# A change to a kernel

A Trainium2 kernel in Tile. Each change is traced through the code before it is run; then its result is given, and at the end why.

## The inputs

From the reference program:

~~~python
D_MODEL = 1024
BATCH = 1
SEQ = 512
DEPTH = 1
CHUNK = 64
MAX_STREAM_CHUNKS = 64
POOL_WINDOWS = (2, 4, 8, 16)
POOL_GROUPS = len(POOL_WINDOWS)
D_POOL = D_MODEL // 2
POOL_GW = D_POOL // POOL_GROUPS
D_CONV = D_MODEL // 2
CONV_WIDTH = 31
N_HEADS = 8
QK_NOPE = 64
QK_ROPE = 32
V_HEAD = 64
Q_LORA = 384
KV_LORA = 256
ROPE_THETA = 10000.0
Q_BLOCK = 128
N_BRANCH = 3
OFF_CONV = D_POOL
OFF_Q = OFF_CONV + 2 * D_CONV
OFF_KV = OFF_Q + Q_LORA
OFF_KR = OFF_KV + KV_LORA
OFF_GATE = OFF_KR + QK_ROPE
D_IN = OFF_GATE + N_BRANCH * D_MODEL
IN_SPLITS = (OFF_CONV, OFF_Q, OFF_KV, OFF_KR, OFF_GATE)
N_EXPERTS = 16
N_GROUPS = 4
EXPERTS_PER_GROUP = N_EXPERTS // N_GROUPS
TOPK_GROUPS = 1
TOP_K = 2
D_EXPERT = 512
MOE_BLOCK = 128
D_PLE = 256
DEEPNORM_ALPHA = (2 * DEPTH) ** 0.25
DEEPNORM_BETA = (8 * DEPTH) ** -0.25
LN_EPS = 1e-5
RMS_EPS = 1e-6
kernel_name = 'hybrid_pool_conv_mla_moe_deepnorm'
~~~

The reference program's inputs, by name, type and shape:

~~~text
x: float32 [1, 512, 1024]
p: float32 [1, 1, 512, 256]
positions: int32 [1, 512]
ln_in_g: float32 [1024]
ln_in_b: float32 [1024]
w_in: float32 [1, 1024, 5280]
b_gate: float32 [1, 3, 1024]
pool_w: float32 [1, 4, 128, 128]
pool_scale: float32 [1, 512]
pool_proj: float32 [1, 512, 1024]
conv_dw: float32 [1, 31, 512]
conv_b: float32 [1, 512]
conv_ln_g: float32 [1, 512]
conv_ln_b: float32 [1, 512]
conv_proj: float32 [1, 512, 1024]
q_norm_g: float32 [1, 384]
w_uq: float32 [1, 384, 768]
kv_norm_g: float32 [1, 256]
w_ukv: float32 [1, 256, 1024]
mla_proj: float32 [1, 512, 1024]
w_out: float32 [1, 1024, 1024]
ln1_g: float32 [1, 1024]
ln1_b: float32 [1, 1024]
w_router: float32 [1024, 16]
router_bias: float32 [16]
exp_w_up: float32 [1, 16, 1024, 1024]
exp_w_down: float32 [1, 16, 512, 1024]
ple_proj: float32 [1, 256, 1024]
ple_gate: float32 [1, 1024, 1024]
ln2_g: float32 [1, 1024]
ln2_b: float32 [1, 1024]
~~~

## The kernel

This version passes the check below. Parts that the changes do not touch are left out, as marked.

~~~python
import itertools
import math
from contextlib import ExitStack
import concourse.bass as bass
import concourse.tile as tile
from concourse import mybir
from concourse._compat import with_exitstack
from concourse.masks import make_identity
F32 = mybir.dt.float32
F32R = mybir.dt.float32r
BF = mybir.dt.bfloat16
I32 = mybir.dt.int32
AF = mybir.ActivationFunctionType
OP = mybir.AluOpType
AX = mybir.AxisListType
PSUM = bass.MemoryType.PSUM
DRAM = bass.MemoryType.DRAM
P = 128
T = 512
D = 1024
KD = D // P
NT = T // P
NH = 8
E = 16
F = 512
CW = 31
ALPHA = 2.0 ** 0.25
LN_EPS = 1e-5
RMS_EPS = 1e-6
OFF_CONV = 512
OFF_Q = 1536
OFF_GATE = 2208
D_IN = 5280
SCALE = 96 ** -0.5
NEG = -1e30
PLO = (0, 240, 502, 764, 1024)
NU = 12
NV = 11
NR = 8
NS = 6
NX = 3
PLE_AT = (1, 3)
NR3 = 7
def sl(i, n=P):
    return slice(i * n, (i + 1) * n)
@with_exitstack
def trunk_kernel(ctx: ExitStack, tc: tile.TileContext, a, out, dbg=None):
    nc = tc.nc
    dbg = dbg or {}
    def pool(stack, name, side="left", **kw):
        return stack.enter_context(tc.tile_pool(name=name, bufs=1, side=side, reuse_waits="tile", **kw))
    const = pool(ctx, "const")
    small = pool(ctx, "small")
    ring = pool(ctx, "ring")
    psum = pool(ctx, "psum", space=PSUM)
    dram = pool(ctx, "dram", space=DRAM)
    mix, mrg, late, late2 = ExitStack(), ExitStack(), ExitStack(), ExitStack()
    pers = pool(ctx, "pers")
    gen = pool(mix, "gen")
    right = pool(mrg, "right", side="right")
    h_d = dram.tile([T, D], F32, name="h_d")
    h1_d = dram.tile([T, D], F32, name="h1_d")
    mg_d = dram.tile([D, T], F32, name="mg_d")
    th_d = dram.tile([D, T], F32, name="th_d")
    acc_d = dram.tile([T + P, D], F32, name="acc_d")
    def unit(name, shape, dt=F32R):
        return gen.tile([P] + list(shape), dt, name=name, tag="u", bufs=NU)
    def punit(name, shape, dt=F32R):
        return pers.tile([P] + list(shape), dt, name=name, tag="v", bufs=NV)
    def runit(name, shape, dt=F32R):
        return right.tile([P] + list(shape), dt, name=name, tag="r", bufs=NR)
    def wide(name, n=T, dt=F32):
        return gen.tile([P, n], dt, name=name, tag="s", bufs=NS)
    def keep2k(name, n=T, dt=F32):
        return gen.tile([P, n], dt, name=name, tag="zc", bufs=6)
    def tiny(name, n, bufs=3, dt=F32):
        return small.tile([P, n], dt, name=name, bufs=bufs)
    def acc(name):
        return psum.tile([P, 512], F32, name=name, tag="acc", bufs=4)
    def trp(name, dt=F32):
        return psum.tile([P, 512], dt, name=name, tag="tr", bufs=2)
    def rows(v, i0, n):
        return bass.AP(tensor=v.tensor, offset=v.offset + i0 * P, ap=[[P, n], [1, P]])
    def bcast(v, off, n):
        return bass.AP(tensor=v.tensor, offset=v.offset + off, ap=[[0, P], [1, n]])
    def tok(v, tt, n, w):
        return bass.AP(tensor=v.tensor, offset=v.offset + tt * P * w, ap=[[w, P], [1, n]])
    def wsrc(v, off, ld, nk, ncol):
        return bass.AP(tensor=v.tensor, offset=v.offset + off, ap=[[ld, P], [P * ld, nk], [1, ncol]])
    def split(raw, hi, lo, scale=None):
        if scale is None:
            nc.scalar.activation(hi, raw, AF.Copy)
            nc.vector.tensor_tensor(out=lo, in0=raw, in1=hi.bitcast(F32), op=OP.subtract)
        else:
            nc.scalar.activation(hi, raw, AF.Copy, scale=scale)
            nc.vector.scalar_tensor_tensor(out=lo, in0=raw, scalar=scale, in1=hi.bitcast(F32),
                                           op0=OP.mult, op1=OP.subtract)
    def mm3(o, lhs, rhs, first, last):
        nc.tensor.matmul(o, lhs[0], rhs[0], start=first, stop=False)
        nc.tensor.matmul(o, lhs[0], rhs[1], start=False, stop=False)
        nc.tensor.matmul(o, lhs[1], rhs[0], start=False, stop=last)
    ALL = slice(None)
    def pair(hl, *idx):
        return hl[0][idx], hl[1][idx]
    chunks = []
    ready = {}
    def want(key, name, off, ld, nk, ncol, alloc=None, gains=None):
        chunks.append((key, name, off, ld, nk, ncol, alloc, gains))
    def ring_hl(nk, ncol):
        return [ring.tile([P, nk, ncol], F32R, name=n, tag=n, bufs=3) for n in ("whi", "wlo")]
    raws = []
    raw_limit = [0]
    emitted = [0]
    def raw_tile(key, shape):
        if key[0] in ("wo", "pg", "pp"):
            return punit("raw", shape, F32)
        return gen.tile([P] + shape, F32, name="raw", tag="raw", bufs=3)
    def emit_raw():
        key, name, off, ld, nk, ncol = chunks[len(raws)][:6]
        if key[:2] == ("pg", 0):
            raw = punit("raw", [nk, E + ncol], F32)
            nc.sync.dma_start(raw[:, :, :E], wsrc(a["w_router"], key[2] * 4 * P * E, E, nk, E))
            nc.sync.dma_start(raw[:, :, E:], wsrc(a[name], off, ld, nk, ncol))
        else:
            raw = raw_tile(key, [nk, ncol])
            nc.sync.dma_start(raw, wsrc(a[name], off, ld, nk, ncol))
        raws.append(raw)
    def emit_chunk():
        i = emitted[0]
        emitted[0] += 1
        key, alloc, gains = chunks[i][0], chunks[i][6], chunks[i][7]
        while len(raws) <= i:
            emit_raw()
        raw = raws[i]
        nk, ncol = raw.shape[1:]
        hl = (alloc or ring_hl)(nk, ncol)
        if gains is None:
            split(raw, hl[0], hl[1])
        else:
            for k in range(nk):
                split(raw[:, k, :], hl[0][:, k, :], hl[1][:, k, :], vcol(*gains[k]))
        ready[key] = hl
    def take(key, ahead=2):
        i = next(i for i, c in enumerate(chunks) if c[0] == key)
        while emitted[0] < min(i + 1 + ahead, len(chunks)):
            emit_chunk()
        while len(raws) < min(i + 4, raw_limit[0]):
            emit_raw()
        return ready.pop(key)
    def junk(n):
        return gen.tile([P, D], BF, name="jk", tag="fa", bufs=1)[:, :n]
# ... lines 152 to 165 left out
    def layer_norm(x, g, b):
        nm, rs = layer_stats(x, D)
        nc.vector.scalar_tensor_tensor(out=x, in0=x, scalar=nm, in1=g, op0=OP.add, op1=OP.mult)
        nc.vector.scalar_tensor_tensor(out=x, in0=x, scalar=rs, in1=b, op0=OP.mult, op1=OP.add)
    def load_gb(g, b, alloc):
        r = []
        for n, v in (("lng", g), ("lnb", b)):
            t = alloc(n, [D], F32)
            nc.sync.dma_start(t, bcast(v, 0, D))
            r.append(t)
        return r
    def dump(name, tt, src):
        if name in dbg:
            nc.gpsimd.dma_start(dbg[name][sl(tt), :], src)
    xt = []
    def load_x(tt):
        x = punit("xt", [D], F32)
        nc.sync.dma_start(x, tok(a["x"], tt, D, D))
        xt.append(x)
    load_x(0)
    gb_in = load_gb(a["ln_in_g"], a["ln_in_b"], punit)
    for tt in range(1, NT):
        load_x(tt)
    ident = const.tile([P, P], F32, name="ident")
    make_identity(nc, ident)
    mhalf = const.tile([P, 8], F32, name="mhalf")
    nc.vector.memset(mhalf, -0.5)
    vr = gen.tile([64, P], F32, name="vr", tag="s", bufs=NS)
# ... lines 194 to 201 left out
    dwr = gen.tile([32, 512], F32, name="dwr", tag="s", bufs=NS)
    nc.scalar.dma_start(dwr[:CW, :], bass.AP(tensor=a["conv_dw"].tensor, offset=a["conv_dw"].offset,
                                              ap=[[512, CW], [1, 512]]))
    pos_i = small.tile([P, NT], I32, name="pos_i", bufs=1)
    nc.scalar.dma_start(pos_i, bass.AP(tensor=a["positions"].tensor, offset=a["positions"].offset,
                                       ap=[[1, P], [P, NT]]))
    for m in range(4):
        want(("ca", m), "w_in", OFF_CONV + P * m, D_IN, KD, P)
        want(("cg", m), "w_in", OFF_CONV + 512 + P * m, D_IN, KD, P)
    for q in range(4):
        want(("lq", q), "w_in", OFF_Q + 2 * q * P * D_IN, D_IN, 2, 384,
             alloc=lambda nk, nc_: [punit(f"wlq{s}", [nk, nc_]) for s in range(2)])
    for q in range(3):
        want(("lk", q), "w_in", OFF_Q + 384 + 3 * q * P * D_IN, D_IN, min(3, KD - 3 * q), 288,
             alloc=lambda nk, nc_: [runit(f"wlk{s}", [nk, nc_]) for s in range(2)])
    for m in range(4):
        want(("pu", m), "w_in", P * m, D_IN, KD, P)
    def want_qkv(hf):
        want(("uq", hf, 0), "w_uq", 384 * hf, 768, 2, 384, gains=[("q_norm_g", 0), ("q_norm_g", 1)])
        want(("uq", hf, 1), "w_uq", 384 * hf + 2 * P * 768, 768, 1, 384, gains=[("q_norm_g", 2)])
        want(("ukv", hf), "w_ukv", 512 * hf, D, 2, 512, gains=[("kv_norm_g", 0), ("kv_norm_g", 1)])
    def want_gates(br, proj):
        for m in range(KD):
            want(("gl", br, m), "w_in", OFF_GATE + br * D + P * m, D_IN, KD, P)
            if proj and m % 2 == 0:
                want(("pj", br, m // 2), proj, P * m, D, 4, 256)
# ... lines 228 to 232 left out
    want_gates(2, "mla_proj")
    for m in range(0, KD, 2):
        want(("pj", 1, m // 2), "conv_proj", P * m, D, 4, 256)
    for n in range(2):
        for q in range(4):
            want(("wo", n, q), "w_out", 2 * q * P * D + 512 * n, D, 2, 512,
                 alloc=(lambda nk, nc_: [res.tile([P, nk, nc_], F32R, name=f"wres{s}", bufs=1) for s in range(2)])
                 if (n, q) == (1, 3) else None)
    for q in range(4):
        if q == 2:
# ... lines 243 to 246 left out
    def new_T(name, alloc):
        return [[alloc(f"{name}{s}{q}", [2, T]) for q in range(KD // 2)] for s in range(2)]
    def kT_of(hl, k, cols):
        return hl[0][k // 2][:, k % 2, cols], hl[1][k // 2][:, k % 2, cols]
    def transpose_split(src, tt, hl):
        for q in range(4):
            pp = trp("tp")
            for k in range(2):
                nc.tensor.transpose(pp[:, sl(k)], src[:, sl(2 * q + k)], ident)
            split(pp[:, :256].rearrange("p (k c) -> p k c", k=2), hl[0][q][:, :, sl(tt)], hl[1][q][:, :, sl(tt)])
    hT = new_T("hT", unit)
    for tt in range(NT):
# ... lines 259 to 262 left out
    def w_in_tile(o, w, cols=ALL):
        for k in range(KD):
            mm3(o[:, cols], pair(w, ALL, k, ALL), kT_of(hT, k, cols), k == 0, k == KD - 1)
    vec = const.tile([P, nvec], F32, name="vec")
    pv = trp("pv")
    nc.tensor.transpose(pv[:, :nvec], vr[:nvec, :], ident[:nvec, :nvec])
    nc.vector.tensor_copy(vec, pv[:, :nvec])
    vhalf = const.tile([P, nvec], F32, name="vhalf")
    nc.vector.tensor_scalar(vhalf, vec, 0.5, None, op0=OP.mult)
    dw = const.tile([P, 4, 32], F32, name="dw")
# ... lines 273 to 277 left out
    def vcol(name, i, half=False):
        c = vo[name] + i
        return (vhalf if half else vec)[:, c:c + 1]
    zs = [keep2k(f"z{m}", CW - 1 + T) for m in range(4)]
    for z in zs:
# ... lines 283 to 289 left out
    def conv_tile(key):
        if key in first:
            return first[key][0]
        ps = acc("c1")
        w_in_tile(ps, take(key))
        return ps
    for m in range(4):
        pa = conv_tile(("ca", m))
        pg = conv_tile(("cg", m))
        th = wide("th")
        nc.scalar.activation(th, pg, AF.Tanh, scale=0.5)
        nc.vector.scalar_tensor_tensor(out=zs[m][:, CW - 1:], in0=th, scalar=1.0, in1=pa, op0=OP.add, op1=OP.mult)
    cvs = [None] * 4
    def taps():
        for m0 in (0, 2):
            for i in range(CW):
                for m in (m0, m0 + 1):
                    z = zs[m]
                    if i == 0:
                        cvs[m] = keep2k(f"cv{m}")
                        nc.vector.tensor_scalar(cvs[m], z[:, 0:T], dw[:, m, 0:1], vcol("conv_b", m),
                                                op0=OP.mult, op1=OP.add)
                    else:
                        nc.vector.scalar_tensor_tensor(out=cvs[m], in0=z[:, i:i + T], scalar=dw[:, m, i:i + 1],
                                                       in1=cvs[m], op0=OP.mult, op1=OP.add)
                    yield
    tap_it = taps()
    def tap(n):
        for _ in range(n):
            next(tap_it, None)
    def conv_norm():
        nrm = []
        for tt in range(NT):
# ... lines 323 to 327 left out
            nc.vector.tensor_tensor(out=nb, in0=nm, in1=rs, op=OP.mult)
            n = wide("cnrm")
            nc.scalar.activation(n, pp, AF.Identity, scale=rs, bias=nb)
            nrm.append(n)
        hl = [[unit(f"cvh{s}{q}", [2, T]) for q in range(2)] for s in range(2)]
        for m in range(4):
            pp = trp("cb")
            for tt in range(NT):
                nc.tensor.transpose(pp[:, sl(tt)], nrm[tt][:, sl(m)], ident)
            th = wide("th")
            nc.scalar.activation(th, pp, AF.Tanh, scale=vcol("conv_ln_g", m, True), bias=vcol("conv_ln_b", m, True))
            uh = wide("uh")
            nc.scalar.activation(uh, pp, AF.Identity, scale=vcol("conv_ln_g", m, True),
                                 bias=vcol("conv_ln_b", m, True))
# ... lines 342 to 344 left out
    posf = const.tile([P, NT], F32, name="posf")
    nc.vector.tensor_copy(posf, pos_i)
    invf = const.tile([P, 16], F32, name="invf")
    for j in range(16):
        nc.gpsimd.memset(invf[:, j:j + 1], float(10000.0 ** (-j / 16.0)))
    ang = const.tile([P, NT, 16], F32, name="ang")
    for tt in range(NT):
        nc.vector.tensor_scalar(ang[:, tt, :], invf, posf[:, tt:tt + 1], None, op0=OP.mult)
    cs = const.tile([P, 2, NT, 16], F32, name="cs")
# ... lines 354 to 357 left out
    for s, (turn, lag) in enumerate(((0.25, 0.5 * math.pi), (0.0, 0.0))):
        kk = small.tile([P, NT, 16], F32, name="kk", bufs=2)
        nc.vector.tensor_scalar(kk, ang, 1.0 / (2.0 * math.pi), turn, op0=OP.mult, op1=OP.add)
        nc.vector.tensor_scalar(kk, kk, magic, magic, op0=OP.add, op1=OP.subtract)
        rr = small.tile([P, NT, 16], F32, name="rr", bufs=2)
# ... lines 363 to 369 left out
    cos2 = const.tile([P, NT, 2, 16], F32, name="cos2")
    sin2 = const.tile([P, NT, 2, 16], F32, name="sin2")
# ... lines 372 to 375 left out
    def rope(o, x, tt, n):
        c = cos2[:, tt:tt + 1]
        s = sin2[:, tt:tt + 1]
        if n > 1:
            c = c.to_broadcast([P, n, 2, 16])
            s = s.to_broadcast([P, n, 2, 16])
        ta = small.tile([P, n, 2, 16], F32, name="ropea", tag=f"ropea{n}", bufs=2)
        tb = small.tile([P, n, 2, 16], F32, name="ropeb", tag=f"ropeb{n}", bufs=2)
        nc.vector.tensor_tensor(out=ta, in0=x, in1=c, op=OP.mult)
        nc.vector.tensor_tensor(out=tb, in0=x, in1=s, op=OP.mult)
        nc.vector.tensor_tensor(out=o[:, :, 0, :], in0=ta[:, :, 0, :], in1=tb[:, :, 1, :], op=OP.add)
        nc.vector.tensor_tensor(out=o[:, :, 1, :], in0=ta[:, :, 1, :], in1=tb[:, :, 0, :], op=OP.add)
    rcnt = const.tile([P, 16], F32, name="rcnt")
# ... lines 389 to 392 left out
    wlk = [take(("lk", q)) for q in range(3)]
    cT = [(unit if k < 4 else punit)(f"cT{k}", [2, T]) for k in range(5)]
    krot = const.tile([P, NT, 1, 2, 16], F32, name="krot")
    for tt in range(NT):
        pq = acc("pq")
        pk = acc("pk")
        for k in range(KD):
            mm3(pq[:, :384], kT_of(hT, k, sl(tt)), pair(wlq[k // 2], ALL, k % 2, ALL), k == 0, k == KD - 1)
        for k in range(KD):
            mm3(pk[:, :288], kT_of(hT, k, sl(tt)), pair(wlk[k // 3], ALL, k % 3, ALL), k == 0, k == KD - 1)
        ss = tiny("ss", 2)
        jk = wide("jk")
        nc.scalar.activation(jk[:, :384], pq[:, :384], AF.Square, accum_out=ss[:, 0:1])
        jk = wide("jk")
        nc.scalar.activation(jk[:, :256], pk[:, :256], AF.Square, accum_out=ss[:, 1:2])
        ms = tiny("ms", 2)
# ... lines 409 to 411 left out
        nc.gpsimd.tensor_tensor(out=rr, in0=ms, in1=mhalf[:, :2], op=OP.pow)
        latq = wide("latq", 384)
        nc.scalar.activation(latq, pq[:, :384], AF.Copy, scale=rr[:, 0:1])
        latk = wide("latk", 256)
        nc.scalar.activation(latk, pk[:, :256], AF.Copy, scale=rr[:, 1:2])
        rope(krot[:, tt], pk[:, 256:288].rearrange("p (n s i) -> p n s i", n=1, s=2), tt, 1)
        for k in range(5):
            pp = trp("tl")
            src = latq[:, sl(k)] if k < 3 else latk[:, sl(k - 3)]
            nc.tensor.transpose(pp[:, :P], src, ident)
            split(pp[:, :P], cT[k][:, 0, sl(tt)], cT[k][:, 1, sl(tt)])
    mh = [[runit(f"mx{s}{q}", [2, T]) for q in range(2)] for s in range(2)]
    pm = [[runit(f"pm{s}{q}", [2, T]) for q in range(2)] for s in range(2)]
    def pool_group(ps, g):
        win = 2 << g
        u = wide("pu", 8 + T)
        nc.gpsimd.memset(u[:, :8], 0.0)
        nc.scalar.activation(u[:, 8:], ps, AF.Copy)
        s0 = u
        step = 1
        while step < win:
            s1 = wide("pu2", 8 + T)
            nc.gpsimd.memset(s1[:, :8], 0.0)
            nc.vector.tensor_tensor(out=s1[:, 8:], in0=s0[:, 8:], in1=s0[:, 8 - step:8 + T - step], op=OP.add)
            s0 = s1
            step *= 2
        mx = wide("mixed")
        nc.vector.scalar_tensor_tensor(out=mx, in0=s0[:, 8:], scalar=1.0 / win, in1=u[:, 8:],
                                       op0=OP.mult, op1=OP.subtract)
# ... lines 441 to 444 left out
    def pool_map(g):
        ps = acc("pg")
        mm3(ps, pair(pw, ALL, g, ALL), (mh[0][g // 2][:, g % 2, :], mh[1][g // 2][:, g % 2, :]), True, True)
        split(ps, pm[0][g // 2][:, g % 2, :], pm[1][g // 2][:, g % 2, :], vcol("pool_scale", g))
# ... lines 449 to 453 left out
    def qkv(hf):
# ... lines 455 to 458 left out
        for tt in range(NT):
# ... lines 460 to 467 left out
            k3 = pk.rearrange("p (h c) -> p h c", h=4)
            qa = wide("qa", 384).rearrange("p (h c) -> p h c", h=4)
            nc.scalar.activation(qa[:, :, :64], q3[:, :, :64], AF.Copy)
            rope(qa[:, :, 64:].rearrange("p h (s i) -> p h s i", s=2),
                 q3[:, :, 64:].rearrange("p h (s i) -> p h s i", s=2), tt, 4)
            ka = wide("ka", 384).rearrange("p (h c) -> p h c", h=4)
            nc.scalar.activation(ka[:, :, :64], k3[:, :, :64], AF.Copy)
            nc.vector.tensor_copy(ka[:, :, 64:],
# ... lines 476 to 488 left out
    def attend(t, h, qp):
# ... lines 490 to 494 left out
        if j == 0 and qp == 0:
            fas[h // 2] = gen.tile([P, T], F32, name="fa", tag="fa", bufs=1)
        fa = fas[h // 2]
        nk = 2 * qp + 2
        ph = [[gen.tile([P, 2, 256], F32R, name=f"pT{s}", tag="pt", bufs=5) for s in range(2)] for _ in range(qp + 1)]
        for s in range(2):
            nc.gpsimd.memset(ph[qp][s][:, 1, 0:P].bitcast(F32), 0.0)
        for qb in (2 * qp, 2 * qp + 1):
            n = P * (qb + 1)
            nn = max(n, 256)
            ps = psum.tile([P, 512], F32, name="sc", tag="sc", bufs=2)
# ... lines 506 to 511 left out
            nc.vector.tensor_scalar(nb, mx, -SCALE, None, op0=OP.mult)
            pr = wide("pr")
            sm = tiny("sm", 1)
            nc.scalar.activation(pr[:, :n], ps[:, :n], AF.Exp, scale=SCALE, bias=nb, accum_out=sm)
# ... lines 516 to 525 left out
        po = psum.tile([P, 512], F32, name="po", tag="sc", bufs=2)
        for s in range(2):
            for kt in range(nk):
                nc.tensor.matmul(po[:, :256], v_[:, kt, j].rearrange("p s c -> p (s c)"), ph[kt // 2][s][:, kt % 2, :],
                                 start=(s == 0 and kt == 0), stop=(s == 1 and kt == nk - 1))
        tm = wide("tm", 256)
        nc.scalar.activation(tm[pb:pb + 64], po[64:128, :256], AF.Copy)
        nc.vector.tensor_tensor(out=fa[pb:pb + 64, sl(qp, 256)], in0=po[0:64, :256], in1=tm[pb:pb + 64], op=OP.add)
# ... lines 534 to 539 left out
    def gate(br, m):
        ps = acc("gl")
        w_in_tile(ps, take(("gl", br, m)))
        th = wide("th")
        nc.scalar.activation(th, ps, AF.Tanh, scale=0.5, bias=vcol("b_gate", br * KD + m, True))
        return th
    wp = {}
    def project(br, m, src, th, part):
        if m % 2 == 0:
            wp[br] = take(("pj", br, m // 2))
        py = acc("y")
        for k in range(4):
            mm3(py, pair(wp[br], ALL, k, sl(m % 2)), (src(0, k), src(1, k)), k == 0, k == 3)
        nc.vector.scalar_tensor_tensor(out=th, in0=th, scalar=1.0, in1=py, op0=OP.add, op1=OP.mult)
        if part:
            pt_ = wide("part")
            nc.gpsimd.dma_start(pt_, mg_d[sl(m), :])
            nc.vector.tensor_tensor(out=th, in0=th, in1=pt_, op=OP.add)
    t0 = qkv(0)
    pw = take(("pw",), 0)
    for g in range(4):
        pool_map(g)
    for m in range(KD):
        th = gate(0, m)
        project(0, m, lambda s, k: pm[s][k // 2][:, k % 2, :], th, False)
# ... lines 565 to 567 left out
    t1 = qkv(1)
    for m in range(KD):
        th = gate(1, m)
        nc.gpsimd.dma_start(th_d[sl(m), :], th)
        attend(t1, 4 + m // 2, m % 2)
        tap(5)
    for m in range(KD):
        th = gate(2, m)
        project(2, m, lambda s, k: att[k // 2][s][:, k % 2, :], th, True)
# ... lines 577 to 580 left out
    mT = new_T("mT", runit)
    for m in range(KD):
        th = wide("thc")
        nc.gpsimd.dma_start(th, th_d[sl(m), :])
        project(1, m, lambda s, k: cvh[s][k // 2][:, k % 2, :], th, True)
# ... lines 586 to 593 left out
    def lunit(name, shape, dt=F32R):
        return lateA.tile([P] + list(shape), dt, name=name, bufs=1)
    def wide(name, n=T, dt=F32):
        return moe.tile([P, n], dt, name=name, tag="s", bufs=4)
    def junk(n):
        return moe.tile([P, D], BF, name="jk", tag="s", bufs=4)[:, :n]
    def rt(n, *s, dt=F32):
        return moe.tile([P] + list(s), dt, name=n, bufs=1)
    zr = wide("zr")
    nc.gpsimd.memset(zr, 0.0)
    for n in range(2):
        nc.gpsimd.dma_start(acc_d[T:T + P, sl(n, 512)], zr)
    gb1 = load_gb(a["ln1_g"], a["ln1_b"], lambda n, s_, dt: res.tile([P] + s_, dt, name=n, bufs=1))
    h1T = new_T("h1T", lunit)
    h1 = []
    for tt in range(NT):
        h1.append(res.tile([P, D], F32, name=f"h1{tt}", bufs=1))
        nc.gpsimd.dma_start(h1[tt], h_d[sl(tt), :])
    pT = [lunit(f"pT{s}", [2, T]) for s in range(2)]
    pt = [wide(f"pt{j}").rearrange("p (t c) -> p t c", t=2) for j in range(2)]
    for j in range(2):
        nc.sync.dma_start(pt[j], bass.AP(tensor=a["p"].tensor, offset=a["p"].offset + j * 2 * P * 256,
# ... lines 616 to 633 left out
    def w_out_tiles(n, q, tt, w):
        for k in range(2):
            mm3(ps[n, tt], kT_of(mT, 2 * q + k, sl(tt)), pair(w, ALL, k, ALL), q == 0 and k == 0, q == 3 and k == 1)
    def w_out_done(n, tt):
        hr = h1[tt][:, sl(n, 512)]
        nc.vector.scalar_tensor_tensor(out=hr, in0=hr, scalar=ALPHA, in1=ps[n, tt], op0=OP.mult, op1=OP.add)
    for tt in range(NT):
# ... lines 641 to 643 left out
        for tt in range(NT):
            w_out_tiles(0, q, tt, w)
    for tt in range(NT):
# ... lines 647 to 649 left out
        for tt in range(NT):
# ... lines 651 to 655 left out
    def norm1(tt):
        ps[1, tt] = acc("wo")
        for q in range(4):
            w_out_tiles(1, q, tt, w2[q])
        w_out_done(1, tt)
        layer_norm(h1[tt], *gb1)
        nc.gpsimd.dma_start(h1_d[sl(tt), :], h1[tt])
        dump("h1", tt, h1[tt])
    norm1(0)
    for tt in range(1, NT):
# ... lines 666 to 669 left out
    def ple_store():
        for tt, q, th in ples:
            nc.gpsimd.dma_start(acc_d[sl(tt), PLO[q]:PLO[q + 1]], th, accum_op=OP.add)
        ples.clear()
    def ple(q):
        c0 = E if q == 0 else 0
        n = PLO[q + 1] - PLO[q]
        w = [take(("pg", q, j), 0) for j in range(2)]
        wp = take(("pp", q), 0)
        for tt in range(NT):
            if q == 0 and tt == 2:
                transpose_split(h1[3], 3, h1T)
                mrg.close()
            ps = acc("plg")[:, :c0 + n]
            for k in range(KD):
                mm3(ps, kT_of(h1T, k, sl(tt)), pair(w[k // 4], ALL, k % 4, ALL), k == 0, k == KD - 1)
            if q == 0:
                nc.scalar.activation(aff[:, tt, :], ps[:, :E], AF.Tanh, scale=0.5)
            th = wide("th", n)
            nc.scalar.activation(th, ps[:, c0:], AF.Tanh, scale=0.5)
            pe = psum.tile([P, 512], F32, name="pe", tag="sc", bufs=2)[:, :n]
            for k in range(2):
                mm3(pe, (pT[0][:, k, sl(tt)], pT[1][:, k, sl(tt)]), pair(wp, ALL, k, ALL), k == 0, k == 1)
            nc.vector.scalar_tensor_tensor(out=th, in0=th, scalar=1.0, in1=pe, op0=OP.add, op1=OP.mult)
            ples.append((tt, q, th))
    ple(0)
    for tt in range(NT):
        nc.scalar.activation(h1[tt], h1[tt], AF.Copy, scale=ALPHA)
        nc.gpsimd.dma_start(acc_d[sl(tt), :], h1[tt])
    late2.close()
    moer = pool(ctx, "moer", side="right")
    nc.vector.tensor_scalar(aff, aff, 1.0, 0.5, op0=OP.add, op1=OP.mult)
    sel = rt("sel", NT, E)
    nc.vector.tensor_tensor(out=sel, in0=aff, in1=rbias[:, None, :].to_broadcast([P, NT, E]), op=OP.add)
    s4 = sel.rearrange("p t (g e) -> p (t g) e", e=4)
    pr6 = rt("pr6", NT * 4, 6)
    nc.vector.tensor_tensor(out=pr6[:, :, 0:3], in0=s4[:, :, 0:3], in1=s4[:, :, 1:4], op=OP.add)
    nc.vector.tensor_tensor(out=pr6[:, :, 3:5], in0=s4[:, :, 0:2], in1=s4[:, :, 2:4], op=OP.add)
    nc.vector.tensor_tensor(out=pr6[:, :, 5:6], in0=s4[:, :, 0:1], in1=s4[:, :, 3:4], op=OP.add)
    gs = rt("gs", NT, 4)
    nc.vector.tensor_reduce(out=gs.rearrange("p t g -> p (t g)"), in_=pr6, axis=AX.X, op=OP.max)
    def first_max(v, n, name, o=None):
        mx = rt(name + "m", NT)
        nc.vector.tensor_reduce(out=mx, in_=v, axis=AX.X, op=OP.max)
        if o is None:
            o = rt(name, NT, n)
        nc.vector.tensor_tensor(out=o, in0=v, in1=mx[:, :, None].to_broadcast([P, NT, n]), op=OP.is_equal)
        nc.vector.tensor_tensor(out=o, in0=o, in1=desc[:, None, :n].to_broadcast([P, NT, n]), op=OP.mult)
        nc.vector.tensor_reduce(out=mx, in_=o, axis=AX.X, op=OP.max)
        nc.vector.tensor_tensor(out=o, in0=desc[:, None, :n].to_broadcast([P, NT, n]),
                                in1=mx[:, :, None].to_broadcast([P, NT, n]), op=OP.is_equal)
        return o
    keep = first_max(gs, 4, "keep")
    selm = rt("selm", NT, E)
    sm4 = selm.rearrange("p t (g e) -> p (t g) e", e=4)
    def per_expert(v):
        return v.rearrange("p t g -> p (t g)")[:, :, None].to_broadcast([P, NT * 4, 4])
    nc.vector.tensor_tensor(out=sm4, in0=s4, in1=per_expert(keep), op=OP.mult)
    off = rt("off", NT, 4)
    nc.vector.tensor_scalar(off, keep, 1.0, 1e30, op0=OP.subtract, op1=OP.mult)
    nc.vector.tensor_tensor(out=sm4, in0=sm4, in1=per_expert(off), op=OP.add)
    rv = [rt(f"rv{c}", NT, 3, E) for c in range(2)]
    oh = [rv[c][:, :, 2, :] for c in range(2)]
    first_max(selm, E, "oh0", oh[0])
    selm2 = rt("selm2", NT, E)
    nc.vector.scalar_tensor_tensor(out=selm2, in0=oh[0], scalar=-2e30, in1=selm, op0=OP.mult, op1=OP.add)
    first_max(selm2, E, "oh1", oh[1])
    ohb = rt("ohb", NT, E, dt=BF)
    nc.vector.tensor_tensor(out=ohb, in0=oh[0], in1=oh[1], op=OP.add)
    pps = trp("pos")
    for tt in range(NT):
        o = pps[:, sl(tt, E)]
        for t2 in range(tt + 1):
            nc.tensor.matmul(o, tri if t2 == tt else ones, ohb[:, t2, :], start=t2 == 0, stop=t2 == tt)
    wts = rt("wts", NT, 2)
    tmpa = rt("tmpa", NT, E)
    for c in range(2):
        nc.vector.tensor_tensor(out=tmpa, in0=aff, in1=oh[c], op=OP.mult)
        nc.vector.tensor_reduce(out=wts[:, :, c], in_=tmpa, axis=AX.X, op=OP.add)
    wsum = rt("wsum", NT)
    nc.vector.tensor_reduce(out=wsum, in_=wts, axis=AX.X, op=OP.add)
    nc.vector.reciprocal(wsum, wsum)
    nc.vector.tensor_tensor(out=wts, in0=wts, in1=wsum[:, :, None].to_broadcast([P, NT, 2]), op=OP.mult)
    for c in range(2):
        nc.vector.tensor_tensor(out=rv[c][:, :, 0, :], in0=oh[c], in1=tokid[:, :, None].to_broadcast([P, NT, E]),
                                op=OP.mult)
        nc.vector.tensor_tensor(out=rv[c][:, :, 1, :], in0=oh[c], in1=wts[:, :, c:c + 1].to_broadcast([P, NT, E]),
                                op=OP.mult)
    pos = rt("pos", NT, E)
    nc.vector.tensor_copy(pos.rearrange("p t e -> p (t e)"), pps[:, :NT * E])
    pk_ = rt("pk", NT, 2)
    tmp = rt("tmpw", NT, E)
    pslot = trp("slot")
    avs = []
    for c in range(2):
        nc.vector.tensor_tensor(out=tmp, in0=pos, in1=oh[c], op=OP.mult)
        nc.vector.tensor_reduce(out=pk_[:, :, c], in_=tmp, axis=AX.X, op=OP.add)
        av = wide("av").rearrange("p (t s) -> p t s", t=NT)
        nc.vector.tensor_tensor(out=av, in0=slotf[:, None, :].to_broadcast([P, NT, P]),
                                in1=pk_[:, :, c:c + 1].to_broadcast([P, NT, P]), op=OP.is_equal)
        for tt in range(NT):
            nc.tensor.matmul(pslot[:, :48], av[:, tt, :], rv[c][:, tt].rearrange("p a e -> p (a e)"),
                             start=(c == 0 and tt == 0), stop=(c == 1 and tt == NT - 1))
    gidx = rt("gidx", E, dt=I32)
    nc.vector.tensor_scalar(gidx, pslot[:, :E], float(T), None, op0=OP.add)
    sv = rt("sv", 3, E)
    nc.vector.tensor_copy(sv.rearrange("p a e -> p (a e)"), pslot[:, :48])
    sif = rt("sif", E)
    nc.vector.tensor_scalar(sif, sv[:, 2, :], -1.0, 1.0, op0=OP.mult, op1=OP.add)
    nc.vector.scalar_tensor_tensor(out=sif, in0=sif, scalar=trash, in1=sv[:, 0, :], op0=OP.mult, op1=OP.add)
    sidx = rt("sidx", E, dt=I32)
    nc.vector.tensor_scalar(sidx, sif, float(T), None, op0=OP.add)
    pcn = trp("cnt")
    for tt in range(NT):
        nc.tensor.matmul(pcn[:, :E], ones, ohb[:, tt, :], start=tt == 0, stop=tt == NT - 1)
    over = rt("over", E)
    nc.vector.tensor_scalar(over, pcn[:, :E], 128.0, None, op0=OP.is_gt)
    for j in (2, 3):
        nc.vector.scalar_tensor_tensor(out=over, in0=pcn[:, :E], scalar=128.0 * j, in1=over, op0=OP.is_gt, op1=OP.add)
    nov = rt("nov", 1)
    nc.vector.tensor_reduce(out=nov, in_=over, axis=AX.X, op=OP.add)
    novi = rt("novi", 1, dt=I32)
    nc.vector.tensor_copy(novi, nov)
    xgs = [moer.tile([P, D], F32, name=f"xg{i}", bufs=1) for i in range(2)]
    for x in xgs:
        nc.gpsimd.memset(x, 0.0)
    xg_next = itertools.cycle(xgs)
    def gather(si):
        xg = next(xg_next)
        nc.gpsimd.indirect_dma_start(out=xg, out_offset=None, in_=h1_d[:, :],
                                     in_offset=bass.IndirectOffsetOnAxis(ap=si, axis=0),
                                     bounds_check=T - 1, oob_is_err=False)
        return xg
    def flip(xg):
        xe = [moer.tile([P, KD, P], F32R, name=f"xe{s}", bufs=2) for s in range(2)]
        for q in range(2):
            pp = trp("tx")
            for k in range(4):
                nc.tensor.transpose(pp[:, sl(k)], xg[:, sl(4 * q + k)], ident)
            split(pp.rearrange("p (k c) -> p k c", k=4), xe[0][:, sl(q, 4), :], xe[1][:, sl(q, 4), :])
        return xe
    def up_proj(xe, w_up, up, count):
        for _ in range(count):
            k, n, w = next(w_up)
            mm3(up[n], pair(xe, ALL, k, ALL), w, k == 0, k == KD - 1)
    def up_start(e, xe):
        up = [acc("up") for _ in range(2)]
        w_up = stream(a["exp_w_up"], e * D * D, KD)
        up_proj(xe, w_up, up, KD)
        return up, w_up, xe
    def glu(up):
        s = wide("s")
        nc.scalar.activation(s, up[0], AF.Silu)
        nc.vector.tensor_tensor(out=s, in0=s, in1=up[1], op=OP.mult)
        return s
    def down_proj(s, w_dn):
        pp = trp("ta")
        for k in range(4):
            nc.tensor.transpose(pp[:, sl(k)], s[:, sl(k)], ident)
        ae = [moer.tile([P, 4, P], F32R, name=f"ae{s_}", bufs=1) for s_ in range(2)]
        split(pp.rearrange("p (k c) -> p k c", k=4), ae[0], ae[1])
        dn = [psum.tile([P, 512], F32, name="dn", tag="sc", bufs=2) for _ in range(2)]
        for k, n, w in w_dn:
            mm3(dn[n], pair(ae, ALL, k, ALL), w, k == 0, k == 3)
        return dn
    def scatter(dn, wt, si):
        yb = moer.tile([P, D], F32, name="yb", bufs=2)
        for n in range(2):
            nc.scalar.activation(yb[:, sl(n, 512)], dn[n], AF.Copy, scale=wt)
        nc.gpsimd.indirect_dma_start(out=acc_d[:, :], out_offset=bass.IndirectOffsetOnAxis(ap=si, axis=0),
                                     in_=yb, in_offset=None, compute_op=OP.add)
    counth = [0]
    raw_slots = [(pers, "v", NV), (moe, "mr2", 2), (moer, "mr3", 1)]
    raw_turn = []
    def mraw_tile(shape):
        if not raw_turn:
            raw_turn.extend(r for r in raw_slots for _ in range(r[2]))
        pl, tag, n = raw_turn.pop(0)
        return pl.tile([P] + shape, F32, name="mraw", tag=tag, bufs=n)
    def moe_hl():
        i = counth[0] % (3 + NX)
        counth[0] += 1
        if i < 3:
            return ring_hl(2, 512)
        return [moer.tile([P, 2, 512], F32R, name=n, bufs=NX) for n in ("xhi", "xlo")]
    def stream(v, off, nk):
        for n in range(2):
            for q in range(nk // 2):
                raw = mraw_tile([2, 512])
                nc.sync.dma_start(raw, wsrc(v, off + 2 * q * P * D + 512 * n, D, 2, 512))
                hl = moe_hl()
                split(raw, hl[0], hl[1])
                for k in range(2):
                    yield 2 * q + k, n, pair(hl, ALL, k, ALL)
    def row_stream(v, base, nk):
        for k in range(nk):
            raw = mraw_tile([2, 512])
            ix = small.tile([P, 1], I32, name="ix", bufs=4)
            nc.vector.tensor_scalar(ix, base, float(k * P), None, op0=OP.add)
            nc.gpsimd.indirect_dma_start(out=raw.rearrange("p n c -> p (n c)"), out_offset=None,
                                         in_=v.rearrange("l e k n -> (l e k) n"),
                                         in_offset=bass.IndirectOffsetOnAxis(ap=ix, axis=0))
            hl = moe_hl()
            split(raw, hl[0], hl[1])
            for n in range(2):
                yield k, n, pair(hl, ALL, n, ALL)
    def extra_block(i, cum, cume, eid, lane):
        def st(n, *s, dt=F32):
            return moe.tile([P] + list(s), dt, name=n, tag="x" + n, bufs=1)
        es = st("es", E)
        nc.vector.tensor_scalar(es, cum, float(i), None, op0=OP.is_le)
        le = st("le", E)
        nc.vector.tensor_scalar(le, cume, float(i), None, op0=OP.is_gt)
        nc.vector.tensor_tensor(out=es, in0=es, in1=le, op=OP.mult)
        eb = st("eb", 2, E)
        nc.vector.tensor_tensor(out=eb[:, 0, :], in0=es, in1=eid, op=OP.mult)
        nc.vector.tensor_scalar(eb[:, 1, :], cum, -1.0, float(i + 1), op0=OP.mult, op1=OP.add)
        nc.vector.tensor_tensor(out=eb[:, 1, :], in0=eb[:, 1, :], in1=es, op=OP.mult)
        er = st("er", 2)
        nc.vector.tensor_reduce(out=er, in_=eb, axis=AX.X, op=OP.add)
        shift = st("shift", 1)
        nc.vector.tensor_scalar(shift, er[:, 1:2], float(P), None, op0=OP.mult)
        pslot = trp("slot")
        for c in range(2):
            for tt in range(NT):
                hit = st("hit", E)
                nc.vector.tensor_tensor(out=hit, in0=oh[c][:, tt, :], in1=es, op=OP.mult)
                rv = st("rvx", 3)
                nc.vector.tensor_reduce(out=rv[:, 2:3], in_=hit, axis=AX.X, op=OP.add)
                nc.vector.tensor_tensor(out=rv[:, 0:1], in0=rv[:, 2:3], in1=tokid[:, tt:tt + 1], op=OP.mult)
                nc.vector.tensor_tensor(out=rv[:, 1:2], in0=rv[:, 2:3], in1=wts[:, tt, c:c + 1], op=OP.mult)
                sp = st("sp", 1)
                nc.vector.tensor_tensor(out=sp, in0=pk_[:, tt, c:c + 1], in1=shift, op=OP.subtract)
                av = wide("av", P)
                nc.vector.tensor_scalar(av, slotf, sp, None, op0=OP.is_equal)
                nc.tensor.matmul(pslot[:, :3], av, rv, start=(c == 0 and tt == 0), stop=(c == 1 and tt == NT - 1))
        sx = st("sx", 3)
        nc.vector.tensor_copy(sx, pslot[:, :3])
        sf = st("sf", 1)
        nc.vector.tensor_scalar(sf, sx[:, 2:3], -1.0, 1.0, op0=OP.mult, op1=OP.add)
        nc.vector.scalar_tensor_tensor(out=sf, in0=sf, scalar=trash, in1=sx[:, 0:1], op0=OP.mult, op1=OP.add)
        si = st("si", 1, dt=I32)
        nc.vector.tensor_scalar(si, sf, float(T), None, op0=OP.add)
        bu = st("bu", 1)
        nc.vector.tensor_scalar(bu, er[:, 0:1], float(D), lane, op0=OP.mult, op1=OP.add)
        bd = st("bd", 1)
        nc.vector.tensor_scalar(bd, er[:, 0:1], float(F), lane, op0=OP.mult, op1=OP.add)
        up = [acc("up") for _ in range(2)]
        up_proj(flip(gather(si)), row_stream(a["exp_w_up"], bu, KD), up, 2 * KD)
        scatter(down_proj(glu(up), row_stream(a["exp_w_down"], bd, 4)), sx[:, 1:2], si)
    def overflow():
        n_extra = nc.values_load(novi[0:1, 0:1], min_val=0, max_val=7)
        with tc.If(n_extra > 0):
            eid = rt("eid", E)
            nc.gpsimd.iota(eid, pattern=[[1, E]], base=0, channel_multiplier=0, allow_small_or_imprecise_dtypes=True)
            lane = rt("lane", 1)
            nc.gpsimd.iota(lane, pattern=[[0, 1]], base=0, channel_multiplier=1, allow_small_or_imprecise_dtypes=True)
            cume = rt("cume", E)
            nc.vector.tensor_copy(cume[:, 0:1], over[:, 0:1])
            for j in range(1, E):
                nc.vector.tensor_tensor(out=cume[:, j:j + 1], in0=cume[:, j - 1:j], in1=over[:, j:j + 1], op=OP.add)
            cum = rt("cum", E)
            nc.vector.tensor_tensor(out=cum, in0=cume, in1=over, op=OP.subtract)
            for i in range(7):
                extra_block(i, cum, cume, eid, lane)
    fin = []
    def final_loads():
        for tt in range(NT):
            fin.append(mraw_tile([D]))
            nc.sync.dma_start(fin[tt], acc_d[sl(tt), :])
    xg = [gather(gidx[:, e:e + 1]) for e in range(2)]
    ple(1)
    ple_store()
    cur = up_start(0, flip(xg[0]))
    for e in range(E):
        up, w_up, xe = cur
        if e + 2 < E:
            xg.append(gather(gidx[:, e + 2:e + 3]))
        if e + 1 < E:
            xe2 = flip(xg[e + 1])
        up_proj(xe, w_up, up, KD)
        s = glu(up)
        if e + 1 < E:
            cur = up_start(e + 1, xe2)
        dn = down_proj(s, stream(a["exp_w_down"], e * F * D, 4))
        if e + 1 < E:
            scatter(dn, sv[:, 1, e:e + 1], sidx[:, e:e + 1])
        if e in PLE_AT:
            ple(2 + PLE_AT.index(e))
            ple_store()
        if e == E - 2:
            pass
            final_loads()
        if e == PLE_AT[1]:
            late.close()
            lateB = pool(ctx, "lateB")
            raw_slots.append((lateB, "mr4", NR3))
            toks = wide("toks")
            nc.gpsimd.iota(toks, pattern=[[1, T]], base=-T, channel_multiplier=0,
                           allow_small_or_imprecise_dtypes=True)
            last_hit = lateB.tile([P, T], F32R, name="last_hit", bufs=1)
            nc.vector.tensor_scalar(last_hit, toks, sv[:, 0, E - 1:E], None, op0=OP.is_equal)
            gb2 = load_gb(a["ln2_g"], a["ln2_b"], lambda n, s_, dt: lateB.tile([P] + s_, dt, name=n, bufs=1))
    wl = sv[:, 1, E - 1:E]
    yl = [moer.tile([P, 2, 512], F32R, name=f"yl{s_}", tag=f"xe{s_}", bufs=2) for s_ in range(2)]
    for n in range(2):
        nc.scalar.activation(yl[0][:, n, :], dn[n], AF.Copy, scale=wl)
        nc.vector.scalar_tensor_tensor(out=yl[1][:, n, :], in0=dn[n], scalar=wl, in1=yl[0][:, n, :].bitcast(F32),
                                       op0=OP.mult, op1=OP.subtract)
    for tt in range(NT):
        r = fin[tt]
        s1 = tiny("s1h", 2)
        for n in range(2):
            po = acc("fin")
            for s_ in range(2):
                nc.tensor.matmul(po, last_hit[:, sl(tt)], yl[s_][:, n, :], start=s_ == 0, stop=s_ == 1)
            nc.vector.scalar_tensor_tensor(out=r[:, sl(n, 512)], in0=po, scalar=1.0, in1=r[:, sl(n, 512)],
                                           op0=OP.mult, op1=OP.add, accum_out=s1[:, n:n + 1])
        nm = tiny("nm", 1)
        nc.vector.tensor_scalar(nm, s1[:, 0:1], s1[:, 1:2], -1.0 / D, op0=OP.add, op1=OP.mult)
        s2 = tiny("s2", 1)
        jk = junk(D)
        nc.scalar.activation(jk, r, AF.Square, bias=nm, accum_out=s2)
        ve = tiny("ve", 1)
        nc.vector.tensor_scalar(ve, s2, 1.0 / D, LN_EPS, op0=OP.mult, op1=OP.add)
        rs = tiny("rs", 1)
        nc.gpsimd.tensor_tensor(out=rs, in0=ve, in1=mhalf[:, :1], op=OP.pow)
        nc.vector.scalar_tensor_tensor(out=r, in0=r, scalar=nm, in1=gb2[0], op0=OP.add, op1=OP.mult)
        nc.vector.scalar_tensor_tensor(out=r, in0=r, scalar=rs, in1=gb2[1], op0=OP.mult, op1=OP.add)
        nc.sync.dma_start(out[sl(tt), :], r)
_INS = ['x', 'p', 'positions', 'ln_in_g', 'ln_in_b', 'w_in', 'b_gate', 'pool_w', 'pool_scale', 'pool_proj',
        'conv_dw', 'conv_b', 'conv_ln_g', 'conv_ln_b', 'conv_proj', 'q_norm_g', 'w_uq', 'kv_norm_g', 'w_ukv',
        'mla_proj', 'w_out', 'ln1_g', 'ln1_b', 'w_router', 'router_bias', 'exp_w_up', 'exp_w_down', 'ple_proj',
        'ple_gate', 'ln2_g', 'ln2_b']
def kernel(**inputs):
    import numpy as np
    import concourse.bacc as bacc
    from concourse.bass_utils import run_bass_kernel_spmd
    nc = bacc.Bacc("TRN2", target_bir_lowering=False, num_devices=1)
    arrays, aps = {}, {}
    for name in _INS:
        v = np.ascontiguousarray(inputs[name])
        arrays[f"in_{name}_dram"] = v
        aps[name] = nc.dram_tensor(f"in_{name}_dram", v.shape, mybir.dt.from_np(v.dtype), kind="ExternalInput").ap()
    out = nc.dram_tensor("out_0_dram", (1, T, D), F32, kind="ExternalOutput").ap()
    with tile.TileContext(nc) as tc:
        trunk_kernel(tc, aps, out.rearrange("b t d -> (b t) d"))
    r = run_bass_kernel_spmd(nc, [arrays], core_ids=[0])
    return r.results[0]["out_0_dram"]
~~~

## The check

Each version is built for the chip and then run in the instruction-level simulator with its race detector on. The run must end, and the outputs must be finite and agree with the reference within bounds. A version can fail by a data race, a semaphore race, a deadlock, NaN or inf, wrong values, a read of memory that it has not written, or a refusal by the build. The simulator fills memory that was never written with NaN and refuses most reads of bytes that still belong to an earlier tile. Tile gives a tile its slot at its first write; tiles of one tag take their slots in the order in which the code first writes them, while other ready work may be reordered; a deadlock over slots is found when the kernel is built. The race detector takes semaphore waits and drains, with what follows from them, as order. Queue order serves between TensorE's matmuls and transposes, except in the row-tile case below; on another engine it does not order a compute instruction's write after an earlier compute instruction's read, whatever the distance. It also counts as data races, when nothing orders them, two engines on one PSUM bank and 32-partition quadrant, reads included; two matmuls from different row tiles of one tiling mode into one bank and quadrant; and two Pool instructions in which different Q7 cores both read or both write the same 16 partitions, the cores being counted from each operand's start partition. A wait on an engine's compute instruction covers its earlier compute instructions. Most reads of SBUF or PSUM bytes last written under another tensor's name are refused, padding included.

## Change 1, to the kernel above

~~~diff
--- before.py
+++ after.py
@@ -40,7 +40,7 @@
 NS = 6
 NX = 3
 PLE_AT = (1, 3)
-NR3 = 7
+NR3 = 1
 def sl(i, n=P):
     return slice(i * n, (i + 1) * n)
 @with_exitstack
@@ -794,8 +794,7 @@
     for x in xgs:
         nc.gpsimd.memset(x, 0.0)
     xg_next = itertools.cycle(xgs)
-    def gather(si):
-        xg = next(xg_next)
+    def gather(si, xg):
         nc.gpsimd.indirect_dma_start(out=xg, out_offset=None, in_=h1_d[:, :],
                                      in_offset=bass.IndirectOffsetOnAxis(ap=si, axis=0),
                                      bounds_check=T - 1, oob_is_err=False)
@@ -900,7 +899,7 @@
                 nc.vector.tensor_tensor(out=rv[:, 1:2], in0=rv[:, 2:3], in1=wts[:, tt, c:c + 1], op=OP.mult)
                 sp = st("sp", 1)
                 nc.vector.tensor_tensor(out=sp, in0=pk_[:, tt, c:c + 1], in1=shift, op=OP.subtract)
-                av = wide("av", P)
+                av = st("av", P)
                 nc.vector.tensor_scalar(av, slotf, sp, None, op0=OP.is_equal)
                 nc.tensor.matmul(pslot[:, :3], av, rv, start=(c == 0 and tt == 0), stop=(c == 1 and tt == NT - 1))
         sx = st("sx", 3)
@@ -915,7 +914,9 @@
         bd = st("bd", 1)
         nc.vector.tensor_scalar(bd, er[:, 0:1], float(F), lane, op0=OP.mult, op1=OP.add)
         up = [acc("up") for _ in range(2)]
-        up_proj(flip(gather(si)), row_stream(a["exp_w_up"], bu, KD), up, 2 * KD)
+        xg = mraw_tile([D])
+        nc.gpsimd.memset(xg, 0.0)
+        up_proj(flip(gather(si, xg)), row_stream(a["exp_w_up"], bu, KD), up, 2 * KD)
         scatter(down_proj(glu(up), row_stream(a["exp_w_down"], bd, 4)), sx[:, 1:2], si)
     def overflow():
         n_extra = nc.values_load(novi[0:1, 0:1], min_val=0, max_val=7)
@@ -932,19 +933,18 @@
             nc.vector.tensor_tensor(out=cum, in0=cume, in1=over, op=OP.subtract)
             for i in range(7):
                 extra_block(i, cum, cume, eid, lane)
-    fin = []
+            final_loads()
     def final_loads():
         for tt in range(NT):
-            fin.append(mraw_tile([D]))
             nc.sync.dma_start(fin[tt], acc_d[sl(tt), :])
-    xg = [gather(gidx[:, e:e + 1]) for e in range(2)]
+    xg = [gather(gidx[:, e:e + 1], next(xg_next)) for e in range(2)]
     ple(1)
     ple_store()
     cur = up_start(0, flip(xg[0]))
     for e in range(E):
         up, w_up, xe = cur
         if e + 2 < E:
-            xg.append(gather(gidx[:, e + 2:e + 3]))
+            xg.append(gather(gidx[:, e + 2:e + 3], next(xg_next)))
         if e + 1 < E:
             xe2 = flip(xg[e + 1])
         up_proj(xe, w_up, up, KD)
@@ -957,9 +957,6 @@
         if e in PLE_AT:
             ple(2 + PLE_AT.index(e))
             ple_store()
-        if e == E - 2:
-            pass
-            final_loads()
         if e == PLE_AT[1]:
             late.close()
             lateB = pool(ctx, "lateB")
@@ -971,11 +968,14 @@
             nc.vector.tensor_scalar(last_hit, toks, sv[:, 0, E - 1:E], None, op0=OP.is_equal)
             gb2 = load_gb(a["ln2_g"], a["ln2_b"], lambda n, s_, dt: lateB.tile([P] + s_, dt, name=n, bufs=1))
     wl = sv[:, 1, E - 1:E]
-    yl = [moer.tile([P, 2, 512], F32R, name=f"yl{s_}", tag=f"xe{s_}", bufs=2) for s_ in range(2)]
+    fin = [lateB.tile([P, D], F32, name=f"fin{tt}", bufs=1) for tt in range(NT)]
+    final_loads()
+    yl = [lateB.tile([P, 2, 512], F32R, name=f"yl{s_}", bufs=1) for s_ in range(2)]
     for n in range(2):
         nc.scalar.activation(yl[0][:, n, :], dn[n], AF.Copy, scale=wl)
         nc.vector.scalar_tensor_tensor(out=yl[1][:, n, :], in0=dn[n], scalar=wl, in1=yl[0][:, n, :].bitcast(F32),
                                        op0=OP.mult, op1=OP.subtract)
+    overflow()
     for tt in range(NT):
         r = fin[tt]
         s1 = tiny("s1h", 2)
~~~

### Trace

1. Hunks in order.
 - `NR3 = 7` becomes 1: the tag `mr4` in `lateB`, added to `raw_slots` at e == 3, has one slot.
 - `gather(si, xg)`: the target tile comes from the caller.
 - `extra_block`: `av` moves from `wide` (tag `s`, 4 slots) to `st` (tag `xav`, 512 bytes per partition).
 - `extra_block`: `xg = mraw_tile([D])`, a Pool memset, then the gather.
 - `overflow`: `final_loads()` is appended, indented inside the `tc.If`.
 - `fin = []` and the append are gone; `final_loads` only issues DMAs into `fin[tt]`.
 - Both main-path gathers pass `next(xg_next)`.
 - The call of `final_loads()` at e == 14 is gone.
 - After the loop: four `fin` tiles in `lateB`, `final_loads()`, `yl` moved from the tags `xe0`/`xe1` to `lateB`, and a new call `overflow()`.

2. Names and closures. `overflow` refers to `final_loads`, defined after it, and through it to `fin`, bound after the loop. Both are bound before `overflow()` runs. `final_loads` needs four entries in `fin`, and the list comprehension makes NT = 4 before the first call. `lateB` is bound in the trip e == 3. In `extra_block`, `xg` is a local assignment, as are `rv` and `pslot`, so the outer list `xg` is not disturbed. No name is unbound.

3. Space in `lateB`. Before: `last_hit` 2 KiB, two `gb2` tiles 8 KiB, `mr4` 7 × 4 = 28 KiB, 38 KiB in all. After: 2 + 8 + 4 (`mr4`) + 16 (`fin`) + 8 (`yl`) = 38 KiB. The sum is the same. The newly called code adds small `x...` tiles in `moe`: es 64, le 64, eb 128, hit 64, av 512 and several of 4 to 12 bytes; `eid`, `cume`, `cum` 64 each, `lane` 4; `ix` 4 × 4 in `small`. That is little over 1 KiB before padding. The whole total cannot be formed, since the opening of `moe` and others is left out.

4. Does the smaller rotation stop the stream? `raw_turn` is refilled with 11 `v`, 2 `mr2`, 1 `mr3` and, after e == 3, 1 `mr4`: 15 tiles per turn. A raw tile in e = 4 is written by a DMA and read by the two instructions of `split`, which wait for no later raw tile. The second `mr4` tile comes 15 tiles after the first, whose `split` stands earlier in the code. With one slot the reuse is slower but has no cycle.

5. Main gathers. Before, `next(xg_next)` ran inside `gather`; now it runs in the argument. Trip e = 0 appends tile 2, which takes `xgs[0]`; e = 1 takes `xgs[1]`; e = 13 makes expert 15's tile in `xgs[1]`. The order of the cycle is the same, and the memset of both tiles stands before the first gather. `flip(xg[e + 1])` in trip e reads the same objects as before. Rows skipped by the bounds check hold zeros or an earlier expert's finite rows, and their weight is zero.

6. First load of `fin`. Does `acc_d` hold everything when it is read? The scatters for e = 0..14 are issued by trip 14, `ple_store` for the last PLE part at e == 3, and the ALPHA·h1 rows before the loop. All write the Tile tensor `acc_d`, and the DMA of `fin[tt]` stands after them, so Tile orders it behind their completion. Expert 15 is not scattered: it comes from `yl` through the matmul with `last_hit`. Each `fin` tile is written in full, 1024 columns, before `r = fin[tt]` reads it. The load is later than before, which costs time only.

7. `yl`. Each half `[:, n, :]` is written by the activation Copy and by the subtraction, n = 0 and 1, and both are read by the matmuls after `overflow()`. The write dtype F32R is as before, and the operands keep their engines and memories. Having left the `xe` tags, `yl` does not hold slots that `flip` in the extra blocks needs.

8. Can a tile alive across the `If` hold a slot needed in it? An `If` is scheduled as one unit, so a release that comes only after it would close a cycle. Inside are needed `acc` (4), `tr` (2), `sc` (2), `s` (4), `xe` (2), `yb`, `ae`, the ring and `x` slots, and the raw tags. `dn` of e = 15 occupies both `sc` slots, but its last reads are the `yl` instructions, which stand before `overflow()`. `up` of e = 15 ended in `glu`. `toks` is read once, by `last_hit` at e == 3. What survives the `If` is `fin`, `yl`, `last_hit`, `gb2`, `mhalf` and `sv`, all in slots of their own. Had `fin` stayed in raw slots, four raw slots would have been held; now none is.

9. Inside one extra block. `av` has one slot: each of the 8 (c, tt) trips writes it on VectorE and reads it in a matmul, in order, so trip 2 waits for trip 1's matmul. `hit`, `rvx` and `sp` behave likewise. `xg` is a raw tile of [P, 1024] fp32, 4 KiB, which fits the tag; the Pool memset writes all of it, then the indirect DMA writes valid rows, ordered as a write after a write by Tile. It is released after the 8 transposes of `flip`, before `row_stream` starts, because the generator is lazy. `up_proj` with count 16 consumes exactly KD × 2 items, with start at k == 0 for each n. The 4 `ix` slots are freed by each gather in turn. No slot cycle appears.

10. Operands in the newly built code. `tensor_scalar(bu, er[:, 0:1], float(D), lane, ...)` mixes an immediate with a [P, 1] pointer, both fp32. `sp` and `shift` are fp32 [P, 1] tiles. Pool instructions (iota, memset) touch SBUF only. The reads of `pslot` are by VectorE, one PSUM tensor input each. Row indices reach at most 16 × 1024, exact in fp32. Nothing illegal shows.

11. Values. `novi` is written from `nov` long before `values_load`. The kernel above never calls `overflow()` and passes, which suggests no expert beyond 128 tokens in the checked inputs; then the branch is not taken. If it is taken, block i has `es` at the expert with cum ≤ i < cume, shift = (i + 1 − cum)·128, and `av` picks positions from 128 on. The scatter adds into `acc_d`, and the second `final_loads()` reloads `fin` after it. Both ways `fin` holds the right sum.

12. Is the join safe? The reader of `fin` after the `If` has two possible last writers: the DMA before the `If` and the one in it. If the branch is skipped, the wait for the first DMA must still hold at the reader. Tile makes all semaphores, conditional blocks included. Nothing printed shows a wait that only the taken branch would carry, but the exact mechanism is not printed either.

13. Weighing. Slots, space in `lateB`, dataflow and operands close. The riskiest new access is the read and rewrite of `fin[tt]` after a skipped `If`; the line that closes it is the unconditional `final_loads()` before `overflow()`, with Tile's tracking of that write. Residual risks are the small growth of `moe` and the conditional join. The forecast is a pass.

Verdict before the run: it passes the check (chance of passing: 77 in 100).

### Result

The version passed the check.

## Why change 1 passed

A near version deadlocked:

~~~text
DeadlockException: Deadlock detected!
Tile xe0_8566 (needed by I-8422, BassTileConditionalBlock from kernel.py::923) is waiting for a slot of tag 'xe0' (without tag= or offset=, a tile's tag is its name) of pool 'moer' (bufs=2); only 1 of that tag's slots is held (by xe0_8226), but this control-flow block can't start until as many are free as its body uses.
If the tiles on a line above must be live at the same time, raise bufs= for their tag or give some of them another tag.
  line 1017, in kernel: with tile.TileContext(nc) as tc:
~~~

From that version to this one:

~~~diff
--- before.py
+++ after.py
@@ -41,5 +41,5 @@
 NX = 3
 PLE_AT = (1, 3)
-NR3 = 5
+NR3 = 1
 def sl(i, n=P):
     return slice(i * n, (i + 1) * n)
@@ -934,8 +934,7 @@
             for i in range(7):
                 extra_block(i, cum, cume, eid, lane)
-    fin = []
+            final_loads()
     def final_loads():
         for tt in range(NT):
-            fin.append(mraw_tile([D]))
             nc.sync.dma_start(fin[tt], acc_d[sl(tt), :])
     xg = [gather(gidx[:, e:e + 1], next(xg_next)) for e in range(2)]
@@ -954,13 +953,9 @@
             cur = up_start(e + 1, xe2)
         dn = down_proj(s, stream(a["exp_w_down"], e * F * D, 4))
-        if e + 1 == E:
-            final_loads()
-        else:
+        if e + 1 < E:
             scatter(dn, sv[:, 1, e:e + 1], sidx[:, e:e + 1])
         if e in PLE_AT:
             ple(2 + PLE_AT.index(e))
             ple_store()
-        if e == E - 2:
-            overflow()
         if e == PLE_AT[1]:
             late.close()
@@ -974,4 +969,6 @@
             gb2 = load_gb(a["ln2_g"], a["ln2_b"], lambda n, s_, dt: lateB.tile([P] + s_, dt, name=n, bufs=1))
     wl = sv[:, 1, E - 1:E]
+    fin = [lateB.tile([P, D], F32, name=f"fin{tt}", bufs=1) for tt in range(NT)]
+    final_loads()
     yl = [lateB.tile([P, 2, 512], F32R, name=f"yl{s_}", bufs=1) for s_ in range(2)]
     for n in range(2):
@@ -979,4 +976,5 @@
         nc.vector.scalar_tensor_tensor(out=yl[1][:, n, :], in0=dn[n], scalar=wl, in1=yl[0][:, n, :].bitcast(F32),
                                        op0=OP.mult, op1=OP.subtract)
+    overflow()
     for tt in range(NT):
         r = fin[tt]
~~~

The place most likely to break is the conditional block's demand for slots. The near version's message states the rule: the `If` can't start "until as many are free as its body uses", and tag `xe0` had one of two slots held by `xe0_8226`.

There `overflow()` ran inside the loop at `if e == E - 2:`, after `cur = up_start(e + 1, xe2)`. That call has already consumed half of `w_up` for expert 15 with `xe2`, and the other half is read only by `up_proj(xe, w_up, up, KD)` in the next trip, after the block. So one `xe0` tile, likely this one, stays live across the `If`, whose `flip` calls need both slots.

In this version `overflow()` stands after the loop and after the `yl` instructions. No expert's `xe` is live there: expert 15's last read is its second `up_proj`, and its `dn` is last read by the `yl` writes. `yl` itself sits in `lateB`, not in `tag=f"xe{s_}"`, and `fin` has its own tiles instead of raw slots, so neither holds a slot that the body needs. The reload of `fin` stands inside the branch, after the extra scatters, and the unconditional `final_loads()` covers a skipped branch.

On a chip. No chip run of this version is shown, and a pass in the simulator leaves that open.

The trace in hindsight. Step 8 decided it: it asked which slots stay held across the `If` and found none that the body needs, citing `dn`'s last reads and the separate slots of `yl` and `fin`. Its rule is the one the near message states. It is wrong to list `sv` among what survives the `If`: `sv` is last read, as `wl`, by the `yl` instructions before `overflow()`. Nothing rests on that.

Step 9 is false in "before `row_stream` starts, because the generator is lazy": `flip` comes first in the code, but Tile may reorder ready work, so the raw loads need not wait for `flip`. Nothing rests on it.

Step 3's 38 KiB holds on both sides: 2 + 8 + 28 and 2 + 8 + 4 + 16 + 8. Step 4's 15 raw tiles also holds.

Step 11's "suggests no expert beyond 128 tokens" is a guess; the result does not settle whether the branch ran. Step 12's doubt about the join is settled for the path the run took; the other is not run. Space is settled by the build.

To carry over. When a Tile conditional block is placed among pipelined work, list per tag the tiles written before it and read after it; as the message shows, a slot that one of them holds can keep the block from starting if its body needs that slot for another tile.
